# A change to a kernel

A Trainium2 kernel in raw Bass for eight cores. Each change is traced through the code before it is run; then its result is given, and at the end why.

## The inputs

From the reference program:

~~~python
D_MODEL = 1024
BATCH = 8
SEQ = 4096
DEPTH = 2
PLE_DIM = 256
N_MIXERS = 2
N_GLA_LAYERS = (DEPTH + 1) // 2
N_SWA_LAYERS = DEPTH // 2
GLA_HEADS = 4
GLA_DK = D_MODEL // 2 // GLA_HEADS
GLA_DV = D_MODEL // GLA_HEADS
GLA_LOWRANK = 16
GLA_TAU = 16.0
GLA_CHUNK = 64
GLA_IN_COLS = 2 * GLA_HEADS * GLA_DK + 2 * GLA_HEADS * GLA_DV + GLA_LOWRANK
SWA_HEAD_DIM = 64
SWA_Q_HEADS = D_MODEL // SWA_HEAD_DIM
SWA_KV_HEADS = 4
SWA_WINDOW = 128
SWA_BLOCK = 128
SWA_IN_COLS = (SWA_Q_HEADS + 2 * SWA_KV_HEADS) * SWA_HEAD_DIM
D_FF = 4 * D_MODEL
DEEPNORM_ALPHA = (2.0 * DEPTH) ** 0.25
DEEPNORM_BETA = (8.0 * DEPTH) ** -0.25
LN_EPS = 1e-5
RMS_EPS = 1e-5
kernel_name = 'hybrid_gla_swa_sink_deepnorm'
def setup_inputs(seed: int = 0) -> dict:
    key = jax.random.key(seed)
    ks = jax.random.split(key, 22)
    nrm = jax.random.normal
    f32 = jnp.float32
    D = D_MODEL
    x = nrm(ks[0], (BATCH, SEQ, D), f32)
    p = nrm(ks[1], (DEPTH, BATCH, SEQ, PLE_DIM), f32)
    gla_w_in = nrm(ks[2], (N_GLA_LAYERS, D, GLA_IN_COLS), f32) * D ** -0.5
    gla_w_gk_up = nrm(ks[3], (N_GLA_LAYERS, GLA_LOWRANK, GLA_HEADS * GLA_DK), f32) * GLA_LOWRANK ** -0.5
    gla_b_gk = 0.1 * nrm(ks[4], (N_GLA_LAYERS, GLA_HEADS * GLA_DK), f32)
    gla_norm_g = 1.0 + 0.02 * nrm(ks[5], (N_GLA_LAYERS, GLA_DV), f32)
    gla_w_out = nrm(ks[6], (N_GLA_LAYERS, GLA_HEADS * GLA_DV, D), f32) * (GLA_HEADS * GLA_DV) ** -0.5 * DEEPNORM_BETA
    swa_w_qkv = nrm(ks[7], (N_SWA_LAYERS, D, SWA_IN_COLS), f32) * D ** -0.5
    swa_b_qkv = 0.02 * nrm(ks[8], (N_SWA_LAYERS, SWA_IN_COLS), f32)
    swa_sinks = 0.5 * nrm(ks[9], (N_SWA_LAYERS, SWA_Q_HEADS), f32)
    swa_w_out = nrm(ks[10], (N_SWA_LAYERS, SWA_Q_HEADS * SWA_HEAD_DIM, D), f32) * (SWA_Q_HEADS * SWA_HEAD_DIM) ** -0.5 * DEEPNORM_BETA
    swa_b_out = 0.02 * nrm(ks[11], (N_SWA_LAYERS, D), f32)
    mlp_w_up = nrm(ks[12], (DEPTH, D, D_FF), f32) * D ** -0.5
    mlp_w_down = nrm(ks[13], (DEPTH, D_FF, D), f32) * D_FF ** -0.5 * DEEPNORM_BETA
    ln1_g = 1.0 + 0.02 * nrm(ks[14], (DEPTH, D), f32)
    ln1_b = 0.02 * nrm(ks[15], (DEPTH, D), f32)
    ln2_g = 1.0 + 0.02 * nrm(ks[16], (DEPTH, D), f32)
    ln2_b = 0.02 * nrm(ks[17], (DEPTH, D), f32)
    ple_w_proj = nrm(ks[18], (DEPTH, PLE_DIM, D), f32) * PLE_DIM ** -0.5
    ple_w_gate = nrm(ks[19], (DEPTH, D, D), f32) * D ** -0.5
    ple_b_gate = 0.02 * nrm(ks[20], (DEPTH, D), f32)
    return {'x': x, 'p': p,
            'gla_w_in': gla_w_in, 'gla_w_gk_up': gla_w_gk_up, 'gla_b_gk': gla_b_gk,
            'gla_norm_g': gla_norm_g, 'gla_w_out': gla_w_out,
            'swa_w_qkv': swa_w_qkv, 'swa_b_qkv': swa_b_qkv, 'swa_sinks': swa_sinks,
            'swa_w_out': swa_w_out, 'swa_b_out': swa_b_out,
            'mlp_w_up': mlp_w_up, 'mlp_w_down': mlp_w_down,
            'ln1_g': ln1_g, 'ln1_b': ln1_b, 'ln2_g': ln2_g, 'ln2_b': ln2_b,
            'ple_w_proj': ple_w_proj, 'ple_w_gate': ple_w_gate, 'ple_b_gate': ple_b_gate}
~~~

## The kernel

This version passes the check below. Parts that the changes do not touch are left out, as marked.

~~~python
from contextlib import ExitStack
import numpy as np
import concourse.bass as bass
import concourse.mybir as mybir
from concourse.bass_utils import run_bass_kernel_spmd
F32 = mybir.dt.float32
BF16 = mybir.dt.bfloat16
AF = mybir.ActivationFunctionType
ALU = mybir.AluOpType
D = 1024
SEQ = 4096
NB = 8
G = 512
NT = G // 128
NG = SEQ // G
NJ = 2 * NG
UW = 4096
ALPHA = float((2.0 * 2) ** 0.25)
LN_EPS = 1e-5
RMS_EPS = 1e-5
GLA_TAU = 16.0
HALF_LN = -0.6931471805599453
QSCALE = float(128 ** -0.5)
SLOTS = 7
def _fm(W):
    K, M = W.shape
    kc, mc = K // 128, M // 128
    return np.ascontiguousarray(W.reshape(kc, 128, mc, 128).transpose(1, 2, 0, 3)).reshape(128, mc * kc * 128)
def _tm(W, width):
    K, M = W.shape
    kc, nh = K // 128, M // width
    return np.ascontiguousarray(W.reshape(kc, 128, nh, width).transpose(1, 2, 0, 3)).reshape(128, nh * kc * width)
def _hperm():
    cols = []
    for c in range(2):
        for j in range(4):
            for hd in (8 * c + j, 8 * c + 4 + j):
                cols.extend(range(hd * 64, hd * 64 + 64))
    return np.array(cols)
# ... lines 40 to 43 left out
UNITS = (L0_UNITS, L1_UNITS)
NU = L0_N + L1_N
SM_BGK, SM_BQ, SM_BK, SM_SNK, SM_ROW, SM_LNC = 0, 4, 12, 14, 22, 278
SM_W = SM_LNC + 64
# ... lines 48 to 51 left out
    hp = _hperm()
# ... lines 53 to 64 left out
    wpj = np.stack([_tm(f(inp["ple_w_proj"][l]), 512) for l in range(2)])
    rows = lambda v: np.ascontiguousarray(np.broadcast_to(f(v).reshape(1, -1), (128, f(v).size)))
    lnr = np.stack([rows(np.concatenate([f(inp[a][l]), f(inp[b][l])])) for l in range(2) for a, b in (("ln1_g", "ln1_b"), ("ln2_g", "ln2_b"))])
# ... lines 68 to 90 left out
def prep_core(x, p):
    T = x.shape[0]
    ng = T // G
    xt = np.ascontiguousarray(x.reshape(ng, G, 8, 128).transpose(0, 3, 2, 1)).reshape(ng, 128, 8 * G)
    pt = np.ascontiguousarray(p.reshape(2, ng, G, 2, 128).transpose(0, 1, 4, 3, 2)).reshape(2, ng, 128, 2 * G)
    return dict(x=np.ascontiguousarray(x), xt=xt, pt=pt)
def layer_of(j):
    return j // NG
def group_of(j):
    return j % NG
def on_act(kind, *key):
    if kind == "up":
        return key[1] % 4 != 3
    if kind == "tr":
        return key[2] % 2 == 1
    if kind == "nrm":
        return key[2] % 2 == 0 and not (layer_of(key[0]) and key[1] == 1)
    if kind in ("v", "hp"):
        return key[1] % 2 == 0
    return key[1] % 2 == 1
SHARED_UP = 4
HALVED = ("up", "tr", "nrm", "v", "hp", "hc", "ot")
def up_steps(j, m0, m1):
    return [[("up", j, m)] for m in range(m0, m1)]
def down_steps(j):
    out = [[("dn", j, half, uu, t)] for half in range(2) for uu in range(4) for t in range(NT)]
    for t in range(1, NT):
        out[-NT + t].append(("rst", j, 2, t - 1))
    out[-2].append(("nrm", j, 2, 0))
    out[-1].append(("nrm", j, 2, 1))
    return out
# ... lines 122 to 142 left out
def tail_steps(j, last_half):
    out = last_half
    out.append((("nrm", j, 1, 3), 0))
    out += [(("tr", j, 1, q), 0.5 if q else 3.0) for q in range(4)]
    out.append((("res", j, 1, 3), 0))
    return out
def wo_steps(j, t):
    out = [(("wo", j, t, 0), 0.7), (("wo", j, t, 1), 0.7)]
    if t:
        out[1:1] = [(("nrm", j, 1, t - 1), 0), (("res", j, 1, t - 1), 0)]
    out.append((("rst", j, 1, t), 0))
    return out
def dense0_steps(j):
    out = [(("gkl", j), 0.6), (("da", j, 0), 0.6), (("da", j, 1), 0)]
    out += [(("v", j, 0, 0), 0.6), (("db", j, 0), 0), (("db", j, 1), 0), (("v", j, 1, 0), 0.6), (("dc", j, 0), 0), (("dc", j, 1), 0)]
    out += [(("v", j, t, 0), 0.6) for t in (2, 3)]
    out += [((k, j, hd), 0.6) for hd in (0, 1) for k in ("q", "k")]
    out += [(("da", j, 2), 0), (("da", j, 3), 0)]
    out += [(("v", j, 0, 1), 0.6), (("db", j, 2), 0), (("db", j, 3), 0), (("v", j, 1, 1), 0.6), (("dc", j, 2), 0), (("dc", j, 3), 0)]
    out += [(("v", j, t, 1), 0.6) for t in (2, 3)]
    out += [((k, j, hd), 0.6) for hd in (2, 3) for k in ("q", "k")]
    out.append((("lh", j), 0))
    late = []
    for half in range(2):
        for t in range(NT):
            out += [(("ra", j, t, half), 0.6)] + late
            late = [(("rb", j, t, half), 0)]
    return out + late
def scan0_steps(j):
    out = [(("kh", j, 0), 0.8), (("ab", j, 0), 0.8), (("kh", j, 1), 0.6), (("ab", j, 1), 0.8)]
    for t in range(NT):
        out += [(("c1", j, t), 1.0), (("c2", j, t), 0), (("sb", j, t), 0)]
        if t:
            proj = wo_steps(j, t - 1)
            out += [(proj[0][0], 1.0)] + proj[1:-2] + [(("og", j, t), 0), (proj[-2][0], 0.3), proj[-1]]
        else:
            out += [(("og", j, t), 0)]
        if t + 2 < NT:
            out += [(("ab", j, t + 2), 1.0), (("kh", j, t + 2), 0.4)]
        out.append((("ot", j, t), 1.2 if t else 2.2))
    last = wo_steps(j, NT - 1)
    last[0] = (last[0][0], 1.5)
    return tail_steps(j, out + last)
# ... lines 186 to 212 left out
def woven(main, side, ahead):
    total = sum(gap for _, gap in side)
    rate = (len(main) - ahead) / total if total else 0
    out, at, due = [], 0, 0.0
    for step, gap in side:
        due += gap * rate
        while at < int(due + 1e-6):
            out += main[at]
            at += 1
        out.append(step)
    for m in main[at:]:
        out += m
    return out
def pre_steps(j):
    if layer_of(j):
        return pre1_steps(j)
    dense = dense0_steps(j)
    if j == 2:
        dense = [(step, gap / 4) for step, gap in dense]
    return dense + scan0_steps(j)
def by_group(side):
    out = []
    for step, gap in side:
        if gap or not out:
            out.append([])
        out[-1].append(step)
    return out
def first_jobs():
    out = [("lx", 0), ("lx", 1)] + [s for s, _ in dense0_steps(0)]
    out.insert(out.index(("v", 0, 2, 1)), ("lp", 0))
    out += woven(by_group(dense0_steps(1)), scan0_steps(0), 2)
    out += woven(up_steps(0, 0, 16), scan0_steps(1), 1)
    for k in range(SHARED_UP):
        for group in up_steps(1, 4 * k, 4 * k + 4) + (up_steps(0, 16 + 4 * k, 20 + 4 * k) if k < 4 else []):
            out += group
    for group in down_steps(0):
        out += group
    return out
def whole_order():
    out = first_jobs()
    casts = 0
    for j in range(1, NJ):
        side = [(("lx", j + 1), 0)] + post_steps(j - 1)
        if j + 1 < NJ:
            side += pre_steps(j + 1)
        else:
            side = side[1:]
            side, held = side[:-8], side[-8:]
        main = up_steps(j, 4 * SHARED_UP if j == 1 else 0, 32) + down_steps(j)
        if 2 <= j < 7:
            for at in (4, 16, 28, 40, 52):
                if casts < L1_N:
                    main[at].append(("bg", casts))
                    casts += 1
        out += woven(main, side, 3)
    assert casts == L1_N
    last = [s for s, _ in post_steps(NJ - 1) if s[0] != "res"]
    rows = [("res", NJ - 1, 2, t) for t in range(NT)]
    held = [s for s, _ in held]
    at = last.index(("tr", NJ - 1, 2, 0))
    return out + last[:at] + rows[:2] + held[:4] + rows[2:] + held[4:] + last[at:]
def unit_of(step):
    kind, j = step[0], step[1] if len(step) > 1 else None
    if j == 1 and (kind in ("v", "q", "k", "ra", "wo") or kind == "up" and step[2] < 4 * SHARED_UP):
        j = 0
    if kind == "up":
        return j, f"up{step[2] // 4}"
    if kind == "dn":
        return j, f"dn{step[2] * 4 + step[3]}"
    if kind == "gt":
        return j, f"gt{step[3]}"
    if kind == "v":
        return j, f"v{step[3]}"
    if kind in ("q", "k"):
        return j, f"{kind}0"
    if kind == "ra":
        return j, f"r{step[3]}"
    if kind == "wo":
        return j, f"wo{step[3]}"
    if kind == "q1":
        return j, f"q{step[2] // 4}"
    if kind in ("k1", "v1"):
        return j, "kv0"
    return None
def block_id(unit):
    j, name = unit
    return UNITS[layer_of(j)][name.rstrip("0123456789")] + int(name.lstrip("abcdefghijklmnopqrstuvwxyz")) + (L0_N if layer_of(j) else 0)
def ring_plan(order):
    first, last = {}, {}
    for i, step in enumerate(order):
# ... lines 303 to 306 left out
    place, behind = {}, {}
    free = [(-1, s) for s in range(SLOTS)]
    for u in sorted(first, key=first.get):
        at, slot = min(free)
        free.remove((at, slot))
        place[u] = slot
# ... lines 313 to 316 left out
    def __init__(self):
        self.value = {}
    def __call__(self, name, n):
        if n <= self.value.get(name, 0):
            return False
        self.value[name] = n
        return True
PE_SEMS = ["up", "dn", "tr", "gt", "pj", "hp", "gkl", "da", "v", "q", "k", "ra", "ab", "kh", "c1", "c2", "ot", "wo", "q1", "k1", "v1", "sc", "va"]
DVE_SEMS = ["ini", "up", "dn", "bst", "mv", "nmr", "nrm", "tr", "gt", "pj", "gb", "hc", "hp", "gkl", "db", "v", "q", "k", "rb", "ab", "sf", "og", "ot",
            "wo", "q1", "v1", "sc", "vd", "vc", "car"]
ACT_SEMS = ["ini", "relu", "up", "lnv", "rst", "nrm", "tr", "res", "gt", "hc", "hp", "da1", "da", "dx", "db", "v", "ra", "kh", "ssq", "lns", "c1", "sb", "ot", "k1", "sc", "lw", "vl", "vb"]
POOL_SEMS = ["ini", "rm", "res", "dc", "rb", "bo", "kv"]
def build_nc():
    order = whole_order()
    place, behind, first = ring_plan(order)
    kept = {}
    for i, step in enumerate(order):
        if step[0] in ("v", "q", "k", "ra") and step[1] == 1:
# ... lines 335 to 338 left out
    seen, fresh = set(), set()
    for u in sorted(first, key=first.get):
        if layer_of(u[0]) == 0 and block_id(u) not in seen:
            seen.add(block_id(u))
            fresh.add(u)
    stores, store_of, stored = [0] * SLOTS, {}, {}
    loads, landed = {}, {}
    for u in sorted(first, key=first.get):
        slot = place[u]
        name = f"cast{slot}" if u in fresh else f"ld{slot}"
        loads[name] = loads.get(name, 0) + 1
        landed[u] = (name, 16 * loads[name])
        stored[u] = stores[slot]
        if u in fresh:
            stores[slot] += 1
            store_of[block_id(u)] = (slot, stores[slot])
    def stores_before(u):
        return stored[u]
    number, count = {}, {}
    for step in order:
        names = [step]
        if step[0] in HALVED:
            names.append((step[0] + ("A" if on_act(*step) else "D"),) + step[1:])
        for m in names:
            count[m[0]] = count.get(m[0], 0) + 1
            number[m] = count[m[0]]
    def N(kind, *key):
        return number.get((kind,) + key, 0)
    def evicted(kind, *key):
        if on_act(kind, *key):
            return "act_" + kind, N(kind + "A", *key)
        return "dve_" + kind, N(kind + "D", *key)
    dn_number = {}
    for step in order:
        if step[0] == "dn" and step[3] == 3:
            dn_number[step[1], step[2], step[4]] = len(dn_number) + 1
    def dn_count(j, half, t):
        return dn_number[j, half, t]
    ups = [step for step in order if step[0] == "up"]
    lnr_uses = []
    for step in order:
# ... lines 380 to 385 left out
    x_d = nc.dram_tensor("x", [SEQ, D], F32, kind="ExternalInput").ap()
    xt_d = nc.dram_tensor("xt", [NG, 128, 8 * G], F32, kind="ExternalInput").ap()
    pt_d = nc.dram_tensor("pt", [2, NG, 128, 2 * G], F32, kind="ExternalInput").ap()
    ws_d = nc.dram_tensor("ws", [NU, 128, UW], F32, kind="ExternalInput").ap()
    wpj_d = nc.dram_tensor("wpj", [2, 128, 2048], F32, kind="ExternalInput").ap()
    lnr_d = nc.dram_tensor("lnr", [4, 128, 2 * D], F32, kind="ExternalInput").ap()
    bor_d = nc.dram_tensor("bor", [128, D], F32, kind="ExternalInput").ap()
    wgl_d = nc.dram_tensor("wgl", [128, 256], F32, kind="ExternalInput").ap()
    wgu_d = nc.dram_tensor("wgu", [128, 512], F32, kind="ExternalInput").ap()
    sm_d = nc.dram_tensor("small", [128, SM_W + 256], F32, kind="ExternalInput").ap()
    bgr_d = nc.dram_tensor("bgr", [128, 2 * D], F32, kind="ExternalInput").ap()
    y_d = nc.dram_tensor("y", [SEQ, D], F32, kind="ExternalOutput").ap()
    wsb_d = nc.dram_tensor("wsb", [NU, 128, UW], BF16).ap()
    h1_d = nc.dram_tensor("hmid", [SEQ, D], F32).ap()
    xt1_d = nc.dram_tensor("xtmid", [NG, 128, 8 * G], BF16).ap()
    bos_d = nc.dram_tensor("bos", [128, D], F32).ap()
    st = ExitStack()
    with st:
        def sb(name, shape, dt):
            return st.enter_context(nc.sbuf_tensor(name, shape, dt))
        h_tok = [sb(f"h{c}", [128, NT, D], F32) for c in range(2)]
        xT = [sb(f"xT{c}", [128, 8, G], BF16) for c in range(2)]
        NAR = 32
        ar = [sb(f"ar{c}", [128, NAR * 512], BF16) for c in range(2)]
        ring = [sb(f"ring{i}", [128, UW], BF16) for i in range(SLOTS)]
        fbuf = [sb(f"fbuf{i}", [128, G], F32) for i in range(4)]
        tmpa = [sb(f"tmpa{i}", [128, G], F32) for i in range(2)]
        lnr = sb("lnr_sb", [128, 2, D], F32)
# ... lines 414 to 419 left out
        pT = sb("pT", [128, 2, G], BF16)
        wpj = sb("wpj_sb", [128, 2048], BF16)
# ... lines 422 to 424 left out
        bgb = sb("bgb", [128, D], BF16)
# ... lines 426 to 430 left out
        mv = [sb(f"mv{c}", [128, NT, 2], F32) for c in range(2)]
        bst = [sb(f"bst{c}", [128, NT, 12], F32) for c in range(2)]
        lnv = [sb(f"lnv{c}", [128, NT], F32) for c in range(2)]
        rstd = [sb(f"rstd{c}", [128, NT], F32) for c in range(2)]
        nmr = [sb(f"nmr{c}", [128, NT], F32) for c in range(2)]
        ebl = [sb(f"ebl{c}", [128, 4, NT], F32) for c in range(2)]
        warm = sb("warm", [128, 1], F32)
        ssq = sb("ssq", [128, 4], F32)
        lns = sb("lns", [128, 4], F32)
        rinv = sb("rinv", [128, 4], F32)
        ps = [st.enter_context(nc.psum_tensor(f"ps{i}", [128, 512], F32)) for i in range(8)]
        psb = [p_[:].bitcast(BF16) for p_ in ps]
        S = {}
        for e, kinds in (("pe", PE_SEMS), ("dve", DVE_SEMS), ("act", ACT_SEMS), ("pool", POOL_SEMS)):
            for k in kinds:
                S[f"{e}_{k}"] = st.enter_context(nc.semaphore(f"{e}_{k}"))
        dma_names = [f"ld{i}" for i in range(SLOTS)] + [f"cast{i}" for i in range(SLOTS)] + [f"wb{i}" for i in range(SLOTS)] + [f"bg{i}" for i in range(4)]
        dma_names += [f"lh{c}{t}" for c in range(2) for t in range(NT)] + [f"sh{c}{t}" for c in range(2) for t in range(NT)]
        dma_names += ["lx0", "lx1", "lm0", "lm1", "sx0", "sx1", "lnr", "pT", "wpj", "bgb", "c_small", "c_rows", "c_wgl", "c_wub", "c_bo", "c_bos"]
        for n in dma_names:
            S[n] = st.enter_context(nc.semaphore(n))
        A_Q, A_K, A_V, A_G, A_X, A_KH, A_A, A_OG, A_S, A_P = 0, 4, 8, 16, 24, 24, 28, 30, 16, 8
        def blk(c, i, n=1):
            return ar[c][:, i * 512:(i + n) * 512]
        def xin(c, kc):
            return blk(c, A_X + kc)
        def gate(c, t):
            return blk(c, A_G + 2 * t, 2)
        def p_blk(c, u, kt, hl):
            return blk(c, A_P + (u % 4) * 4 + kt * 2 + hl)
        def heads(ap):
            return ap.rearrange("p (j i) -> p j i", j=4)
        def slot_of(step):
            return ring[place[unit_of(step)]]
        def load_of(step):
            return landed[unit_of(step)]
        def chain(j):
            return j % 2
        def ln_col(j, w):
            return SM_LNC + layer_of(j) * 32 + (w - 1) * 16
        def half_of(i):
            return slice(i * 512, (i + 1) * 512)
        def tile_of(t):
            return slice(t * 128, (t + 1) * 128)
        side = {}
        turn = 0
        for step in order:
# ... lines 478 to 494 left out
        def bank_of(step):
            if step[0] == "up":
                return step[2] % 4
            if step[0] == "dn":
                return step[4]
            return side[step]
        def input_ready(j):
            return ("lx" if layer_of(j) == 0 else "lm") + str(chain(j)), 16 * (group_of(j) // 2 + 1)
        def hid_ready(j, m):
            return (("act_up", N("upA", j, m)), ("dve_up", N("upD", j, m)))
        def rows_ready(j, t):
            return f"lh{chain(j)}{t}", 16 * (j // 2 + 1)
        def normed(j, w):
            return N("trA", j, w, 3), N("trD", j, w, 2)
        last_gt = lambda j: N("gt", j, NT - 1, 1)
        with nc.Block() as block:
            @block.tensor
            def _(pe):
                due = Reached()
                empty = {b: ("dve_ini", 0) for b in range(8)}
                for step in order:
                    kind = step[0]
                    if unit_of(step) is not None:
                        wt = slot_of(step)
                        name, n = load_of(step)
                        if due(name, n):
                            pe.wait_ge(S[name], n)
                    if kind == "up":
                        _, j, m = step
                        c, b = chain(j), bank_of(step)
# ... lines 525 to 610 left out
                    elif kind == "gkl":
                        _, j = step
                        c, b = chain(j), bank_of(step)
                        name, n = empty[b]
                        if due(name, n):
                            pe.wait_ge(S[name], n)
                        name, n = input_ready(j)
                        if due(name, n):
                            pe.wait_ge(S[name], n)
                        if due("c_wgl", 16):
                            pe.wait_ge(S["c_wgl"], 16)
                        for kc in range(8):
                            g = kc % 4
# ... lines 624 to 626 left out
                    elif kind == "da":
# ... lines 628 to 632 left out
                        if due("dve_gkl", N("gkl", j)):
                            pe.wait_ge(S["dve_gkl"], N("gkl", j))
                        if due("c_wub", 16):
                            pe.wait_ge(S["c_wub"], 16)
                        pe.matmul(ps[b][:], lhsT=wub[:, hd * 128:(hd + 1) * 128], rhs=blk(c, A_S), start=True, stop=True).then_inc(S["pe_da"], 1)
                        empty[b] = ("act_da1", N(*step))
                    elif kind == "v":
# ... lines 640 to 762 left out
                    elif kind == "q1":
                        _, j, cc = step
                        c, b = chain(j), bank_of(step)
                        name, n = empty[b]
                        if due(name, n):
                            pe.wait_ge(S[name], n)
                        name, n = input_ready(j)
                        if due(name, n):
                            pe.wait_ge(S[name], n)
                        for kc in range(8):
                            ins = pe.matmul(ps[b][:], lhsT=wt[:, ((cc % 4) * 8 + kc) * 128:((cc % 4) * 8 + kc + 1) * 128], rhs=xin(c, kc), start=(kc == 0), stop=(kc == 7))
                        ins.then_inc(S["pe_q1"], 1)
# ... lines 775 to 841 left out
            def _(dve):
# ... lines 843 to 848 left out
                dve.memset(carry[:, 0:3072], 0.0)
                dve.wait_ge(S["c_small"], 16)
                dve.tensor_scalar(out=nbgk[:], in0=small[:, SM_BGK:SM_BGK + 4], scalar1=-1.0, scalar2=None, op0=ALU.mult).then_inc(S["dve_ini"], 1)
                xnb_free = {t: ("pe_tr", 0) for t in range(NT)}
                halves = 0
                for step in order:
                    kind = step[0]
                    if kind == "up" and not on_act(*step):
                        _, j, m = step
                        c, b = chain(j), bank_of(step)
                        if due("act_relu", N(*step)):
                            dve.wait_ge(S["act_relu"], N(*step))
                        dve.tensor_tensor(out=blk(c, m), in0=tmpa[m % 2][:], in1=ps[b][:], op=ALU.mult).then_inc(S["dve_up"], 1)
                    elif kind == "dn" and step[3] == 3:
                        _, j, half, uu, t = step
# ... lines 864 to 867 left out
                        if due("pool_res", N("res", j, 1, t)):
                            dve.wait_ge(S["pool_res"], N("res", j, 1, t))
                        dve.scalar_tensor_tensor(out=hs, in0=hs, scalar=ALPHA, in1=ps[b][:], op0=ALU.mult, op1=ALU.add).then_inc(S["dve_dn"], 1)
                        n = dn_count(j, half, t)
                        if due("dve_dn", n):
                            dve.wait_ge(S["dve_dn"], n)
                        dve.bn_stats(out=bst[c][:, t, half * 6:(half + 1) * 6], in_=hs).then_inc(S["dve_bst"], 1)
                        halves += 1
                        if half == 1:
# ... lines 877 to 949 left out
                    elif kind == "db":
                        _, j, hd = step
                        X, E = fbuf[(hd % 2) * 2], fbuf[(hd % 2) * 2 + 1]
# ... lines 953 to 979 left out
                        dve.scalar_tensor_tensor(out=sg[:], in0=sg[:], scalar=1.0, in1=ps[bank_of(("ra", j, t, half))][:], op0=ALU.add, op1=ALU.mult).then_inc(S["dve_rb"], 1)
# ... lines 981 to 1086 left out
                    elif kind == "va":
                        _, j, u = step
                        b0, cp, dn = bank_of(step), u % 2, fbuf[(u % 2) * 2]
                        if due("act_ini", 1):
                            dve.wait_ge(S["act_ini"], 1)
                        if due("pe_va", N(*step)):
                            dve.wait_ge(S["pe_va"], N(*step))
                        dve.tensor_tensor(out=heads(dn[:]), in0=heads(ps[b0 + 1][:]), in1=esink[:, cp * 4:(cp + 1) * 4].unsqueeze(2).broadcast_to([128, 4, 128]), op=ALU.add).then_inc(S["dve_vd"], 1)
                    elif kind == "vc":
                        _, j, u = step
                        c, b0, cp, dn = chain(j), bank_of(("va", j, u)), u % 2, fbuf[(u % 2) * 2]
                        if due(f"sx{c}", 16 * (NG // 2)):
                            dve.wait_ge(S[f"sx{c}"], 16 * (NG // 2))
                        if due("act_vb", N("vb", j, u)):
                            dve.wait_ge(S["act_vb"], N("vb", j, u))
                        dve.tensor_tensor(out=xT[c][:, cp * 4:(cp + 1) * 4, tile_of(u // 2)], in0=heads(ps[b0][:]), in1=heads(dn[:]), op=ALU.mult).then_inc(S["dve_vc"], 1)
            @block.scalar
            def _(act):
                due = Reached()
                act.wait_ge(S["c_small"], 16)
                act.activation(out=esink[:], in_=small[:, SM_SNK:SM_SNK + 8], func=AF.Exp).then_inc(S["act_ini"], 1)
                act.wait_ge(S["c_bo"], 16)
                act.mul(out=lnr[:, 1, :], in_=lnr[:, 0, :], mul=1.0 / ALPHA).then_inc(S["act_ini"], 1)
                xnb_free = {t: ("pe_tr", 0) for t in range(NT)}
                for step in order:
                    kind = step[0]
                    if kind == "up":
                        _, j, m = step
                        c, b, i = chain(j), bank_of(step), m % 2
                        if N(*step) > 2:
# ... lines 1117 to 1122 left out
                        if on_act(*step):
                            if due("act_relu", N(*step)):
                                act.wait_ge(S["act_relu"], N(*step))
                            act.activation(out=blk(c, m), in_=tmpa[i][:], func=AF.Square).then_inc(S["act_up"], 1)
                    elif kind == "rst":
                        _, j, w, t = step
# ... lines 1129 to 1192 left out
                    elif kind == "da":
                        _, j, hd = step
                        X = fbuf[(hd % 2) * 2]
# ... lines 1196 to 1211 left out
                    elif kind == "dc":
                        _, j, hd = step
                        X, E = fbuf[(hd % 2) * 2], fbuf[(hd % 2) * 2 + 1]
# ... lines 1215 to 1317 left out
            def _(pool):
                due = Reached()
                def cast_blocks(units):
                    for u in units:
                        slot = place[u]
                        if u in fresh:
                            pool.dma_start(out=ring[slot][:], in_=ws_d[block_id(u)]).then_inc(S[f"cast{slot}"], 16)
                def rows_next(turn):
                    if turn < len(lnr_uses):
                        if lnr_uses[turn][0] == "bo":
                            pool.dma_start(out=lnr[:, 0, :], in_=bos_d[:, :]).then_inc(S["lnr"], 16)
                        else:
                            _, j, w = lnr_uses[turn]
                            pool.dma_start(out=lnr[:].rearrange("p a d -> p (a d)"), in_=lnr_d[layer_of(j) * 2 + w - 1]).then_inc(S["lnr"], 16)
                pool.dma_start(out=wgl[:].rearrange("p k j -> p (k j)"), in_=wgl_d[:, :]).then_inc(S["c_wgl"], 16)
                pool.dma_start(out=wub[:], in_=wgu_d[:, :]).then_inc(S["c_wub"], 16)
                pool.dma_start(out=blk(0, A_X, 8), in_=xt_d[0]).then_inc(S["lx0"], 16)
                cast_blocks(behind[-1][:3])
                pool.wait_ge(S["dve_ini"], 1)
                pool.affine_select(out=identb[:], in_=identb[:], pattern=[[-1, 128]], compare_op=ALU.is_equal, fill=0.0, base=0, channel_multiplier=1).then_inc(S["pool_ini"], 1)
                pool.affine_select(out=mask2[:, 1, :], in_=mask2[:, 1, :], pattern=[[1, 128]], compare_op=ALU.is_ge, fill=0.0, base=0, channel_multiplier=-1).then_inc(S["pool_ini"], 1)
                pool.affine_select(out=mask2[:, 0, :], in_=mask2[:, 0, :], pattern=[[-1, 128]], compare_op=ALU.is_gt, fill=0.0, base=0, channel_multiplier=1).then_inc(S["pool_ini"], 1)
                cast_blocks(behind[-1][3:6])
                pool.dma_start(out=blk(1, A_X, 8), in_=xt_d[1]).then_inc(S["lx1"], 16)
                cast_blocks(behind[-1][6:])
                pool.wait_ge(S["c_bos"], 16)
                rows_next(0)
                for i, step in enumerate(order):
                    kind = step[0]
                    if kind == "lx" and 2 <= step[1] < NG:
                        _, j = step
                        c = chain(j)
                        if due("pe_dn", N("dn", j - 2, 1, 3, NT - 1)):
                            pool.wait_ge(S["pe_dn"], N("dn", j - 2, 1, 3, NT - 1))
                        pool.dma_start(out=blk(c, A_X, 8), in_=xt_d[group_of(j)]).then_inc(S[f"lx{c}"], 16)
                    elif kind == "bg":
                        _, k = step
# ... lines 1355 to 1359 left out
                        if k >= 4:
                            if due(f"bg{k % 4}", 16 * (k // 4)):
                                pool.wait_ge(S[f"bg{k % 4}"], 16 * (k // 4))
                        pool.dma_start(out=wsb_d[L0_N + k], in_=ws_d[L0_N + k]).then_inc(S[f"bg{k % 4}"], 16)
                    elif kind == "lp":
                        _, j = step
# ... lines 1366 to 1423 left out
                    for u in behind.get(i, ()):
                        if u in fresh:
# ... lines 1426 to 1429 left out
                            if due(f"wb{slot}", 16 * stores_before(u)):
                                pool.wait_ge(S[f"wb{slot}"], 16 * stores_before(u))
                            pool.dma_start(out=ring[slot][:], in_=ws_d[block_id(u)]).then_inc(S[f"cast{slot}"], 16)
            @block.sync
            def _(sp):
                due = Reached()
                sp.dma_start(out=small[:, 0:SM_ROW], in_=sm_d[:, 0:SM_ROW]).then_inc(S["c_small"], 16)
                sp.dma_start(out=small[:, SM_ROW:SM_W], in_=sm_d[:, SM_ROW + 256:SM_W + 256]).then_inc(S["c_rows"], 16)
                sp.dma_start(out=lnr[:, 0, :], in_=bor_d[:, :]).then_inc(S["c_bo"], 16)
                sp.wait_ge(S["act_ini"], 2)
                sp.dma_start(out=bos_d[:, :], in_=lnr[:, 1, :]).then_inc(S["c_bos"], 16)
                for i, step in enumerate(order):
                    kind = step[0]
                    if kind == "lx" and step[1] >= NG:
                        _, j = step
                        c = chain(j)
                        if due("pe_dn", N("dn", j - 2, 1, 3, NT - 1)):
                            sp.wait_ge(S["pe_dn"], N("dn", j - 2, 1, 3, NT - 1))
                        n = 16 * (group_of(j) // 2 + 1)
                        if due(f"sx{group_of(j) % 2}", n):
                            sp.wait_ge(S[f"sx{group_of(j) % 2}"], n)
                        sp.dma_start(out=blk(c, A_X, 8), in_=xt1_d[group_of(j)]).then_inc(S[f"lm{c}"], 16)
                    elif kind == "lh":
                        _, j = step
                        c, g = chain(j), group_of(j)
                        if j == NG:
                            if due("pool_rb", N("rb", NG - 1, NT - 1, 1)):
                                sp.wait_ge(S["pool_rb"], N("rb", NG - 1, NT - 1, 1))
                            sp.dma_start(out=small[:, SM_ROW:SM_ROW + 256], in_=sm_d[:, SM_ROW:SM_ROW + 256]).then_inc(S["c_rows"], 16)
                        for t in range(NT):
                            n = 16 * (j // 2)
                            if due(f"sh{c}{t}", n):
                                sp.wait_ge(S[f"sh{c}{t}"], n)
                            src = x_d if layer_of(j) == 0 else h1_d
                            sp.dma_start(out=h_tok[c][:, t, :], in_=src[g * G + t * 128:g * G + (t + 1) * 128, :]).then_inc(S[f"lh{c}{t}"], 16)
                    elif kind == "gb" and step[3] == 1:
                        _, j, t, half = step
                        c, g = chain(j), group_of(j)
                        if due("dve_gb", N(*step)):
                            sp.wait_ge(S["dve_gb"], N(*step))
                        dst = h1_d if layer_of(j) == 0 else y_d
                        sp.dma_start(out=dst[g * G + t * 128:g * G + (t + 1) * 128, :], in_=h_tok[c][:, t, :]).then_inc(S[f"sh{c}{t}"], 16)
                    elif kind == "hp" and step[2] == NT - 1:
                        _, j, t = step
                        c = chain(j)
                        if due("act_hp", N("hpA", j, 2)):
                            sp.wait_ge(S["act_hp"], N("hpA", j, 2))
                        if due("dve_hp", N("hpD", j, 3)):
                            sp.wait_ge(S["dve_hp"], N("hpD", j, 3))
                        sp.dma_start(out=xt1_d[group_of(j)], in_=xT[c][:].rearrange("p k t -> p (k t)")).then_inc(S[f"sx{c}"], 16)
                    for u in store_at.get(i, ()):
                        if u in fresh:
                            slot = place[u]
                            name, n = landed[u]
                            if due(name, n):
                                sp.wait_ge(S[name], n)
                            sp.dma_start(out=wsb_d[block_id(u)], in_=ring[slot][:]).then_inc(S[f"wb{slot}"], 16)
                    for u in behind.get(i, ()):
                        if u not in fresh:
                            slot = place[u]
                            name = "pe_" + kind
                            if due(name, N(*step)):
                                sp.wait_ge(S[name], N(*step))
                            if due(f"wb{slot}", 16 * stores_before(u)):
                                sp.wait_ge(S[f"wb{slot}"], 16 * stores_before(u))
                            if layer_of(u[0]) == 0:
                                ws_slot, ws_n = store_of[block_id(u)]
                                if due(f"wb{ws_slot}", 16 * ws_n):
                                    sp.wait_ge(S[f"wb{ws_slot}"], 16 * ws_n)
                            else:
                                k = block_id(u) - L0_N
                                if due(f"bg{k % 4}", 16 * (k // 4 + 1)):
                                    sp.wait_ge(S[f"bg{k % 4}"], 16 * (k // 4 + 1))
                            sp.dma_start(out=ring[slot][:], in_=wsb_d[block_id(u)]).then_inc(S[f"ld{slot}"], 16)
                for c in range(2):
# ... lines 1505 to 1507 left out
def kernel(**inputs):
    shared = prep_shared(inputs)
    x = np.asarray(inputs["x"], np.float32)
    p = np.asarray(inputs["p"], np.float32)
    nc = build_nc()
    in_maps = []
    for c in range(NB):
        m = dict(shared)
        m.update(prep_core(x[c], p[:, c]))
        in_maps.append(m)
    res = run_bass_kernel_spmd(nc, in_maps, core_ids=list(range(NB)))
    return np.stack([r["y"] for r in res.results], axis=0).astype(np.float32)
~~~

## The check

Each version is built for the chip and then run in the instruction-level simulator with its race detector on. The run must end, and the outputs must be finite and agree with the reference within bounds. A version can fail by a data race, a semaphore race, a deadlock, NaN or inf, wrong values, a read of memory that it has not written, or a refusal by the build. The simulator fills memory that was never written with NaN and refuses most reads of bytes that still belong to an earlier tile.

## Change 1, to the kernel above

~~~diff
--- before.py
+++ after.py
@@ -109,6 +109,7 @@
         return key[1] % 2 == 0
     return key[1] % 2 == 1
 SHARED_UP = 4
+STAGED = [None] + [(0, name) for name in ("v0", "q0", "k0", "v1", "r0", "r1")]
 HALVED = ("up", "tr", "nrm", "v", "hp", "hc", "ot")
 def up_steps(j, m0, m1):
     return [[("up", j, m)] for m in range(m0, m1)]
@@ -239,7 +240,11 @@
     return out
 def first_jobs():
     out = [("lx", 0), ("lx", 1)] + [s for s, _ in dense0_steps(0)]
-    out.insert(out.index(("v", 0, 2, 1)), ("lp", 0))
+    out.insert(out.index(("ra", 0, 3, 1)), ("lp", 0))
+    needed = [("gkl", 0), ("v", 0, 0, 0), ("v", 0, 2, 0), ("q", 0, 0), ("q", 0, 1), ("v", 0, 2, 1), ("q", 0, 3)]
+    for s, step in enumerate(needed):
+        out.insert(out.index(step), ("cv", s))
+    out.insert(out.index(("ra", 0, 0, 0)), ("lb", 0))
     out += woven(by_group(dense0_steps(1)), scan0_steps(0), 2)
     out += woven(up_steps(0, 0, 16), scan0_steps(1), 1)
     for k in range(SHARED_UP):
@@ -322,9 +327,9 @@
         self.value[name] = n
         return True
 PE_SEMS = ["up", "dn", "tr", "gt", "pj", "hp", "gkl", "da", "v", "q", "k", "ra", "ab", "kh", "c1", "c2", "ot", "wo", "q1", "k1", "v1", "sc", "va"]
-DVE_SEMS = ["ini", "up", "dn", "bst", "mv", "nmr", "nrm", "tr", "gt", "pj", "gb", "hc", "hp", "gkl", "db", "v", "q", "k", "rb", "ab", "sf", "og", "ot",
+DVE_SEMS = ["ini", "cv", "up", "dn", "bst", "mv", "nmr", "nrm", "tr", "gt", "pj", "gb", "hc", "hp", "gkl", "db", "v", "q", "k", "rb", "ab", "sf", "og", "ot",
             "wo", "q1", "v1", "sc", "vd", "vc", "car"]
-ACT_SEMS = ["ini", "relu", "up", "lnv", "rst", "nrm", "tr", "res", "gt", "hc", "hp", "da1", "da", "dx", "db", "v", "ra", "kh", "ssq", "lns", "c1", "sb", "ot", "k1", "sc", "lw", "vl", "vb"]
+ACT_SEMS = ["ini", "cv", "relu", "up", "lnv", "rst", "nrm", "tr", "res", "gt", "hc", "hp", "da1", "da", "dx", "db", "v", "ra", "kh", "ssq", "lns", "c1", "sb", "ot", "k1", "sc", "lw", "vl", "vb"]
 POOL_SEMS = ["ini", "rm", "res", "dc", "rb", "bo", "kv"]
 def build_nc():
     order = whole_order()
@@ -341,13 +346,17 @@
         if layer_of(u[0]) == 0 and block_id(u) not in seen:
             seen.add(block_id(u))
             fresh.add(u)
+    assert [u for u in sorted(first, key=first.get)][:6] == STAGED[1:]
     stores, store_of, stored = [0] * SLOTS, {}, {}
     loads, landed = {}, {}
     for u in sorted(first, key=first.get):
         slot = place[u]
-        name = f"cast{slot}" if u in fresh else f"ld{slot}"
-        loads[name] = loads.get(name, 0) + 1
-        landed[u] = (name, 16 * loads[name])
+        if u in STAGED:
+            landed[u] = (("act_cv", STAGED.index(u) + 1), ("dve_cv", STAGED.index(u) + 1))
+        else:
+            name = f"cast{slot}" if u in fresh else f"ld{slot}"
+            loads[name] = loads.get(name, 0) + 1
+            landed[u] = ((name, 16 * loads[name]),)
         stored[u] = stores[slot]
         if u in fresh:
             stores[slot] += 1
@@ -446,7 +455,7 @@
                 S[f"{e}_{k}"] = st.enter_context(nc.semaphore(f"{e}_{k}"))
         dma_names = [f"ld{i}" for i in range(SLOTS)] + [f"cast{i}" for i in range(SLOTS)] + [f"wb{i}" for i in range(SLOTS)] + [f"bg{i}" for i in range(4)]
         dma_names += [f"lh{c}{t}" for c in range(2) for t in range(NT)] + [f"sh{c}{t}" for c in range(2) for t in range(NT)]
-        dma_names += ["lx0", "lx1", "lm0", "lm1", "sx0", "sx1", "lnr", "pT", "wpj", "bgb", "c_small", "c_rows", "c_wgl", "c_wub", "c_bo", "c_bos"]
+        dma_names += ["stg0", "stg1", "stg2", "stg3", "lx0", "lx1", "lm0", "lm1", "sx0", "sx1", "lnr", "pT", "wpj", "bgb", "c_small", "c_rows", "c_wgl", "c_wub", "c_bo", "c_bos"]
         for n in dma_names:
             S[n] = st.enter_context(nc.semaphore(n))
         A_Q, A_K, A_V, A_G, A_X, A_KH, A_A, A_OG, A_S, A_P = 0, 4, 8, 16, 24, 24, 28, 30, 16, 8
@@ -499,7 +508,16 @@
                 return step[4]
             return side[step]
         def input_ready(j):
-            return ("lx" if layer_of(j) == 0 else "lm") + str(chain(j)), 16 * (group_of(j) // 2 + 1)
+            if j == 0:
+                return ("act_cv", 1), ("dve_cv", 1)
+            if layer_of(j) == 0:
+                return ((f"lx{chain(j)}", 16 * (group_of(j) // 2 + (1 if j % 2 else 0))),)
+            return ((f"lm{chain(j)}", 16 * (group_of(j) // 2 + 1)),)
+        stages = [ar[1][:, 8192:16384].bitcast(F32), h_tok[0][:].rearrange("p t d -> p (t d)"), h_tok[1][:].rearrange("p t d -> p (t d)"), ar[1][:, 0:8192].bitcast(F32)]
+        def stage_of(s):
+            k = s % 4 if s < 4 else s - 4
+            target = ar[0][:, A_X * 512:(A_X + 8) * 512] if s == 0 else ring[place[STAGED[s]]][:]
+            return stages[k], f"stg{k}", 16 if s < 4 else 32, target
         def hid_ready(j, m):
             return (("act_up", N("upA", j, m)), ("dve_up", N("upD", j, m)))
         def rows_ready(j, t):
@@ -516,9 +534,9 @@
                     kind = step[0]
                     if unit_of(step) is not None:
                         wt = slot_of(step)
-                        name, n = load_of(step)
-                        if due(name, n):
-                            pe.wait_ge(S[name], n)
+                        for name, n in load_of(step):
+                            if due(name, n):
+                                pe.wait_ge(S[name], n)
                     if kind == "up":
                         _, j, m = step
                         c, b = chain(j), bank_of(step)
@@ -614,9 +632,9 @@
                         name, n = empty[b]
                         if due(name, n):
                             pe.wait_ge(S[name], n)
-                        name, n = input_ready(j)
-                        if due(name, n):
-                            pe.wait_ge(S[name], n)
+                        for name, n in input_ready(j):
+                            if due(name, n):
+                                pe.wait_ge(S[name], n)
                         if due("c_wgl", 16):
                             pe.wait_ge(S["c_wgl"], 16)
                         for kc in range(8):
@@ -766,9 +784,9 @@
                         name, n = empty[b]
                         if due(name, n):
                             pe.wait_ge(S[name], n)
-                        name, n = input_ready(j)
-                        if due(name, n):
-                            pe.wait_ge(S[name], n)
+                        for name, n in input_ready(j):
+                            if due(name, n):
+                                pe.wait_ge(S[name], n)
                         for kc in range(8):
                             ins = pe.matmul(ps[b][:], lhsT=wt[:, ((cc % 4) * 8 + kc) * 128:((cc % 4) * 8 + kc + 1) * 128], rhs=xin(c, kc), start=(kc == 0), stop=(kc == 7))
                         ins.then_inc(S["pe_q1"], 1)
@@ -853,7 +871,13 @@
                 halves = 0
                 for step in order:
                     kind = step[0]
-                    if kind == "up" and not on_act(*step):
+                    if kind == "cv":
+                        _, s = step
+                        stage, name, n, target = stage_of(s)
+                        if due(name, n):
+                            dve.wait_ge(S[name], n)
+                        dve.tensor_copy(out=target[:, 2048:4096], in_=stage[:, 2048:4096]).then_inc(S["dve_cv"], 1)
+                    elif kind == "up" and not on_act(*step):
                         _, j, m = step
                         c, b = chain(j), bank_of(step)
                         if due("act_relu", N(*step)):
@@ -1105,12 +1129,19 @@
                 due = Reached()
                 act.wait_ge(S["c_small"], 16)
                 act.activation(out=esink[:], in_=small[:, SM_SNK:SM_SNK + 8], func=AF.Exp).then_inc(S["act_ini"], 1)
-                act.wait_ge(S["c_bo"], 16)
-                act.mul(out=lnr[:, 1, :], in_=lnr[:, 0, :], mul=1.0 / ALPHA).then_inc(S["act_ini"], 1)
                 xnb_free = {t: ("pe_tr", 0) for t in range(NT)}
                 for step in order:
                     kind = step[0]
-                    if kind == "up":
+                    if kind == "cv":
+                        _, s = step
+                        stage, name, n, target = stage_of(s)
+                        if due(name, n):
+                            act.wait_ge(S[name], n)
+                        act.copy(out=target[:, 0:2048], in_=stage[:, 0:2048]).then_inc(S["act_cv"], 1)
+                    elif kind == "lb":
+                        act.wait_ge(S["c_bo"], 16)
+                        act.mul(out=lnr[:, 1, :], in_=lnr[:, 0, :], mul=1.0 / ALPHA).then_inc(S["act_ini"], 1)
+                    elif kind == "up":
                         _, j, m = step
                         c, b, i = chain(j), bank_of(step), m % 2
                         if N(*step) > 2:
@@ -1331,20 +1362,21 @@
                             pool.dma_start(out=lnr[:].rearrange("p a d -> p (a d)"), in_=lnr_d[layer_of(j) * 2 + w - 1]).then_inc(S["lnr"], 16)
                 pool.dma_start(out=wgl[:].rearrange("p k j -> p (k j)"), in_=wgl_d[:, :]).then_inc(S["c_wgl"], 16)
                 pool.dma_start(out=wub[:], in_=wgu_d[:, :]).then_inc(S["c_wub"], 16)
-                pool.dma_start(out=blk(0, A_X, 8), in_=xt_d[0]).then_inc(S["lx0"], 16)
-                cast_blocks(behind[-1][:3])
                 pool.wait_ge(S["dve_ini"], 1)
                 pool.affine_select(out=identb[:], in_=identb[:], pattern=[[-1, 128]], compare_op=ALU.is_equal, fill=0.0, base=0, channel_multiplier=1).then_inc(S["pool_ini"], 1)
                 pool.affine_select(out=mask2[:, 1, :], in_=mask2[:, 1, :], pattern=[[1, 128]], compare_op=ALU.is_ge, fill=0.0, base=0, channel_multiplier=-1).then_inc(S["pool_ini"], 1)
                 pool.affine_select(out=mask2[:, 0, :], in_=mask2[:, 0, :], pattern=[[-1, 128]], compare_op=ALU.is_gt, fill=0.0, base=0, channel_multiplier=1).then_inc(S["pool_ini"], 1)
-                cast_blocks(behind[-1][3:6])
+                pool.wait_ge(S["stg3"], 16)
+                cast_blocks(behind[-1][6:])
+                pool.wait_ge(S["act_cv"], 5)
+                pool.wait_ge(S["dve_cv"], 5)
                 pool.dma_start(out=blk(1, A_X, 8), in_=xt_d[1]).then_inc(S["lx1"], 16)
-                cast_blocks(behind[-1][6:])
-                pool.wait_ge(S["c_bos"], 16)
-                rows_next(0)
                 for i, step in enumerate(order):
                     kind = step[0]
-                    if kind == "lx" and 2 <= step[1] < NG:
+                    if kind == "lb":
+                        pool.wait_ge(S["c_bos"], 16)
+                        rows_next(0)
+                    elif kind == "lx" and 2 <= step[1] < NG:
                         _, j = step
                         c = chain(j)
                         if due("pe_dn", N("dn", j - 2, 1, 3, NT - 1)):
@@ -1433,11 +1465,20 @@
             @block.sync
             def _(sp):
                 due = Reached()
+                def stage_in(s):
+                    stage, name, n, target = stage_of(s)
+                    src = xt_d[0] if s == 0 else ws_d[block_id(STAGED[s])]
+                    sp.dma_start(out=stage, in_=src).then_inc(S[name], 16)
+                stage_in(0)
                 sp.dma_start(out=small[:, 0:SM_ROW], in_=sm_d[:, 0:SM_ROW]).then_inc(S["c_small"], 16)
+                for s in (1, 2, 3):
+                    stage_in(s)
+                for s in (4, 5, 6):
+                    sp.wait_ge(S["act_cv"], s - 3)
+                    sp.wait_ge(S["dve_cv"], s - 3)
+                    stage_in(s)
                 sp.dma_start(out=small[:, SM_ROW:SM_W], in_=sm_d[:, SM_ROW + 256:SM_W + 256]).then_inc(S["c_rows"], 16)
                 sp.dma_start(out=lnr[:, 0, :], in_=bor_d[:, :]).then_inc(S["c_bo"], 16)
-                sp.wait_ge(S["act_ini"], 2)
-                sp.dma_start(out=bos_d[:, :], in_=lnr[:, 1, :]).then_inc(S["c_bos"], 16)
                 for i, step in enumerate(order):
                     kind = step[0]
                     if kind == "lx" and step[1] >= NG:
@@ -1449,9 +1490,17 @@
                         if due(f"sx{group_of(j) % 2}", n):
                             sp.wait_ge(S[f"sx{group_of(j) % 2}"], n)
                         sp.dma_start(out=blk(c, A_X, 8), in_=xt1_d[group_of(j)]).then_inc(S[f"lm{c}"], 16)
+                    elif kind == "lb":
+                        sp.wait_ge(S["act_ini"], 2)
+                        sp.dma_start(out=bos_d[:, :], in_=lnr[:, 1, :]).then_inc(S["c_bos"], 16)
                     elif kind == "lh":
                         _, j = step
                         c, g = chain(j), group_of(j)
+                        if j < 2:
+                            if due("act_cv", 6 + j):
+                                sp.wait_ge(S["act_cv"], 6 + j)
+                            if due("dve_cv", 6 + j):
+                                sp.wait_ge(S["dve_cv"], 6 + j)
                         if j == NG:
                             if due("pool_rb", N("rb", NG - 1, NT - 1, 1)):
                                 sp.wait_ge(S["pool_rb"], N("rb", NG - 1, NT - 1, 1))
@@ -1480,9 +1529,9 @@
                     for u in store_at.get(i, ()):
                         if u in fresh:
                             slot = place[u]
-                            name, n = landed[u]
-                            if due(name, n):
-                                sp.wait_ge(S[name], n)
+                            for name, n in landed[u]:
+                                if due(name, n):
+                                    sp.wait_ge(S[name], n)
                             sp.dma_start(out=wsb_d[block_id(u)], in_=ring[slot][:]).then_inc(S[f"wb{slot}"], 16)
                     for u in behind.get(i, ()):
                         if u not in fresh:
~~~

### Trace

1. The diff, hunk by hunk.
- `STAGED`: None plus six layer-0 units v0, q0, k0, v1, r0, r1.
- `first_jobs`: `lp` moves to before `("ra",0,3,1)`; seven `("cv", s)` steps and one `("lb", 0)` are inserted.
- Semaphores `dve_cv`, `act_cv`, `stg0..3` are added.
- `landed` becomes a tuple of pairs; staged units map to the cv pair at index+1.
- `input_ready`: j=0 maps to the cv pair, odd j keeps its count, and other even layer-0 groups lose one increment.
- `stages`/`stage_of`: four fp32 views over `ar[1]` and `h_tok`.
- PE: loops over the pairs in three places.
- DVE and ACT: one half copy per `cv`; ACT's `lnr` multiply moves to `lb`.
- Pool: the x load of group 0 and the first six casts go; new waits; `lx1` load after cv 5; `rows_next(0)` moves to `lb`.
- SP: seven stage loads, `bos` store moved to `lb`, `lh` waits for j<2, store waits loop.

2. Stage shapes. `ar[c]` is [128, 16384] BF16. `ar[1][:, 8192:16384].bitcast(F32)` is [128, 4096] fp32, and so is `h_tok` as 4 x 1024. `xt_d[0]` is [128, 8*512=4096] and `ws_d[i]` is [128, 4096]. Targets are [128, 4096] bf16. SP's DMAs are now fp32 to fp32, so no cast on HWDGE, which the Trainium skill reserves for GpSimd. The copies cast on VectorE and ScalarE, SBUF to SBUF. Is `.bitcast` legal on a sliced AP? The passing line `psb = [p_[:].bitcast(BF16) ...]` uses it on an AP; the widening case has an even width and a 16384-byte offset, a multiple of 4. Closed as far as printed.

3. Stage indices. s=0..3 use stage 0..3 with `stg` 16. s=4,5,6 use stage 0,1,2 with 32. SP's waits before s=4,5,6 are cv >= 1, 2, 3 on both engines: s=4 overwrites stage 0 after cv 0, s=5 stage 1 after cv 1, s=6 stage 2 after cv 2. Each reload follows both readers, and the earlier load's 16 was awaited by those readers, so `stg` sees one load at a time.

4. Order of `cv` against dense0. Steps: gkl, da0, da1, v00, db, db, v10, dc, dc, v20, v30, q0, k0, q1, k1, da2, da3, v(0,1), db, db, v(1,1), dc, dc, v(2,1), v(3,1), q2, k2, q3, k3, lh, ra... The insertions give cv0 before gkl, cv1 before v00, cv2 before v20, cv3 before q0, cv4 before q1, cv5 before v(2,1), cv6 before q3.
Needs: v0 is cv index 1, awaited with 2; q0 index 2, awaited 3; k0 index 3, awaited 4; v1 index 4, awaited 5; r0 6; r1 7. Every cv precedes the first use in order: q at q0 needs cv2 (before v20), k needs cv3, v1 at v(0,1) needs cv4. r0 needs cv5, r1 cv6. No PE wait lies ahead of its producer.

5. Can a cv on ACT or DVE block? cv4 waits `stg0`>=32, which needs SP after cv>=1. cv5 needs `stg1` after cv 2; cv6 `stg2` after cv 3. SP before those waits holds only `c_small`. So ACT and DVE startup waits on `c_small` come after `stage_in(0)`, with no back wait. DVE's earlier steps also involve `dve_gkl` from PE, which needs cv0 only, and `dve_db`, which needs ACT's da. ACT's dc or v evictions need earlier PE steps. No cycle appears.

6. Targets against other writers. `ring[place[STAGED[s]]]`: the six first units take distinct slots if `free` holds (-1, s) for all seven; units are placed in first-use order, giving slots 0..5 by `min(free)`. The lines after are partly left out, but a slot freed later has at >= 0, so -1 entries go first. The seventh goes to `behind[-1][6:]` on Pool. `cast_blocks(behind[-1][6:])` is therefore slot 6. Slot 6's cast is counted as `cast6`, 16. For staged slots, later fresh units use `cast{slot}` starting at 16 because `loads` skipped the staged one; the increments match.
Cast6's source and target do not touch stages. Pool's wait `stg3`>=16 is satisfied by load 3 only; stage 3 is loaded once. Fine.

7. The `ar` and `h_tok` overlays. Stage 0 is `ar[1]` columns 8192..16383, blocks 16..31, covering A_G, A_X, A_S of chain 1. `lx1` writes blocks 24..31 of `ar[1]`; Pool waits cv >= 5 on both, so cv4's read of stage 0 is done. Stage 3 is blocks 0..15 of `ar[1]`, read last at cv3. Stage 0 covers blocks 16..23 too. Who first writes `ar[1]` for group 1? Its `gkl` result goes to `blk(c, A_S)`, block 16 of `ar[1]`, after PE's gkl of j=1. That waits `lx1`>=16, which follows cv 5. Chain 1 Q, K, V blocks 0..15 are written by evictions of PE steps after it. Block 16 written by DVE after PE's gkl, transitively after act_cv 5. Ordered.

8. `h_tok` overlays. Stage 1 is read last by cv5, stage 2 by cv6. `lh` of j=0 writes `h_tok[0]`: waits cv >= 6 on both, so cv5 done. j=1: cv >= 7, cv6 done. Any other use of `h_tok[0]` before `lh`? `lh` 0 comes after cv6 in order. Can something in group 0 before `lh` use `h_tok`? Printed users are dn, wo, res, later. Is SP's `due` recorder harmed by the raw waits? They were not recorded, so `due` waits again; harmless.

9. `input_ready` for chain 0: j=0 cv pair; j=2 gives 16*(1+0)=16, and the j=2 load is now the first on `lx0`: 16. j=4: 32, second. j=1: 16, j=3: 32. Right. Are there other users of `input_ready` in left-out lines? Every unpacking site that is printed (`gkl`, `q1`) is changed to a loop, and the old form appears nowhere in the printed code. The PE reads of `xin(0, kc)` in the other group-0 projections come later in PE order than `gkl`, which has waited.

10. The `bos` path at `lb`. Insertion before `("ra",0,0,0)` puts it after `lh` 0. SP: `c_bo` is issued at startup. ACT waits 16 and writes `lnr[:,1,:]`, `act_ini` 2. SP waits 2, stores, `c_bos` 16. Pool waits 16, then overwrites `lnr`. SP passes `lh` on cv 6, which ACT and DVE meet at cv5, earlier in order than `lb`. No circle. `lnr` is read before that only by this chain; its first row use needs layer-0 `nrm`/`res` steps, which follow in order.

11. Pool's new startup wait. Pool now stands at `act_cv`>=5, `dve_cv`>=5 before its loop, and its loop does part of the `dc` steps (`POOL_SEMS` has "dc", "rb"). cv4 comes after `dc` 0 and 1 in order. Does ACT or DVE need `pool_dc` before cv4? Between lie `dc`, v evictions, q0 and k0. If a q0 or k0 eviction on DVE needed Pool's `dc` output, DVE would never reach cv4 and the kernel would hang. The Pool and eviction bodies (lines 1366 to 1423, 877 to 949, 953 to 979, 981 to 1086) are left out. What is visible: the next reuse of `fbuf[0..1]` is `da` 2, placed after q1 and k1, so after cv4; a reuse wait on `pool_dc` would not close a circle. ACT has its own `dc` branch over X and E, which suggests that the exponentials come from ACT and Pool's share is a side product. The printed lines show no circle, though this remains the open risk.

12. `lp` moved later: it still precedes group 1's dense work, and its body is left out. Its consumers in `post_steps(0)` are scheduled at j=1 or later, so order holds. `unit_of(("cv", s))` returns None, including s=1, since the kind is not in the remap list; `cv` is not in `HALVED`. Store waits on `landed` iterate over pairs, so `wsb` stores of staged slots see both halves.

13. Weighing. The riskiest new access is SP's reload of stages 0 to 2 over staging memory and Pool's `lx1` over stage 0; `sp.wait_ge(S["act_cv"], s - 3)` with its DVE twin, and the two Pool waits for 5, close these. The one unresolved point is Pool's `dc` share behind its wait. A pass is the forecast, with a hang the likeliest alternative.

Verdict before the run: it passes the check (chance of passing: 73 in 100).

### Result

The version passed the check. It also gave the right result on a Trainium2 chip.

## Why change 1 passed

A near version deadlocked:

~~~text
DeadlockException: Deadlock detected!
simulate(): machine quiescent with 5 timeline(s) still parked — deadlock:
  Core 0: DVE waits for PL, PL waits for SP, SP waits for ACT, ACT waits for DVE.
  Core 0: DVE is stuck at I-18754 (EventSemaphore, just before kernel.py:981): pool_dc (Sem186) is 0 and must be >= 1. PL I-29403 (TensorCopy, kernel.py:1411) would add 1, but comes 3 instructions after I-29400, where PL is stuck; 31 more instructions would add to it.
  Core 0: PL is stuck at I-29400 (EventSemaphore, just before kernel.py:1362): c_bos (Sem250) is 0 and must be >= 16. SP I-30523 (DMACopy, kernel.py:1494) would add 16, but comes 7 instructions after I-30516, where SP is stuck.
[cut]
~~~

From that version to this one:

~~~diff
--- before.py
+++ after.py
@@ -1372,9 +1372,10 @@
                 pool.wait_ge(S["dve_cv"], 5)
                 pool.dma_start(out=blk(1, A_X, 8), in_=xt_d[1]).then_inc(S["lx1"], 16)
-                pool.wait_ge(S["c_bos"], 16)
-                rows_next(0)
                 for i, step in enumerate(order):
                     kind = step[0]
-                    if kind == "lx" and 2 <= step[1] < NG:
+                    if kind == "lb":
+                        pool.wait_ge(S["c_bos"], 16)
+                        rows_next(0)
+                    elif kind == "lx" and 2 <= step[1] < NG:
                         _, j = step
                         c = chain(j)
~~~

The likeliest break was Pool's `pool.wait_ge(S["c_bos"], 16)`. This change moves the `bos` store on SP to the `lb` step, behind SP's `lh` waits for `act_cv` and `dve_cv` at 6. Those counts need cv5, which comes after the `db` steps for heads 2 and 3.

The near version kept Pool's wait ahead of its step loop. Pool I-29400 stood on `c_bos`, so the TensorCopy I-29403 that raises `pool_dc` never ran. DVE I-18754 waited for `pool_dc` 1. ACT waited for DVE, SP for ACT, Pool for SP. SP's stuck wait is 7 instructions before the store: likely `act_cv` 6, then the `dve_cv` wait, four row loads, the `act_ini` wait and the store.

The line that holds is `if kind == "lb":` on Pool. The Pool wait then stands where ACT and SP do their `lb` work, after group 0's four `dc` steps in `order`.

The remaining prologue waits for cv 5 are harmless: cv4 precedes `da` 2, and the blocked DVE wait likely belongs to `db` 2, where `fbuf` is reused. The rule, from the code and the message: a wait at the head of an in-order queue also holds everything behind it.

The trace in hindsight. Steps 10 and 11 came nearest. Step 10 followed `c_bos` over SP, ACT and Pool, but never asked which Pool work stands behind that wait, where the near version broke.

Step 5, "which needs cv0 only": false. PE's first `gkl` also waits for `c_wgl` 16, which Pool issues first, so nothing blocks. "SP before those waits holds only `c_small`" leaves out the four stage loads there, which wait for nothing. That step also left `pool_dc` out of DVE's needs.

Step 8, "Printed users are dn, wo, res": false. By name, the printed engine code uses `h_tok` only in the `lh` loads and `gb` stores, beside the stage views.

Steps 6, 8, 11 and 12 leaned on left-out lines; step 11's "side product" was a guess. The pass settles its doubt about Pool's cv 5 wait.

To carry over. When a producer is moved later on one queue, check that every consumer's wait moves to a matching place, and list what the consumer's queue holds behind that wait and who needs it.
